# A change to a kernel

A Trainium2 kernel in Tile. Each change is traced through the code before it is run; then its result is given, and at the end why.

## The inputs

From the reference program:

~~~python
D_MODEL = 2048
BATCH = 1
SEQ = 256
DEPTH = 2
CHUNK = 64
EXPAND = 2
D_INNER = EXPAND * D_MODEL
HEAD_DIM = 128
N_HEADS = D_INNER // HEAD_DIM
N_LEFT_CHUNKS = 8
BAND = (N_LEFT_CHUNKS + 1) * CHUNK
REL_CLIP = 256
N_REL = 2 * REL_CLIP + 1
Q_BLOCK = 128
N_A_LAYERS = DEPTH // 2
N_B_LAYERS = DEPTH - N_A_LAYERS
EPS = 1e-6
NEG_INF = -1e30
kernel_name = "yoco_chunked_relbias_forgetting_attn"
_drawn_inputs = setup_inputs
def setup_inputs(seed: int = 0) -> dict:
    key = jax.random.key(seed)
    ks = jax.random.split(key, 16)
    f32 = jnp.float32
    d_scale = D_MODEL ** -0.5
    out_scale = 0.5 * D_INNER ** -0.5
    x = jax.random.normal(ks[0], (BATCH, SEQ, D_MODEL), f32)
    a_norm = 1.0 + 0.02 * jax.random.normal(ks[1], (N_A_LAYERS, D_MODEL), f32)
    a_w_in = d_scale * jax.random.normal(ks[2], (N_A_LAYERS, D_MODEL, 4 * D_INNER), f32)
    a_rel_bias = 0.1 * jax.random.normal(ks[3], (N_A_LAYERS, N_HEADS, N_REL), f32)
    a_w_out = out_scale * jax.random.normal(ks[4], (N_A_LAYERS, D_INNER, D_MODEL), f32)
    kv_norm = 1.0 + 0.02 * jax.random.normal(ks[5], (D_MODEL,), f32)
    kv_w = d_scale * jax.random.normal(ks[6], (D_MODEL, 2 * D_INNER), f32)
    f_w = d_scale * jax.random.normal(ks[7], (D_MODEL, N_HEADS), f32)
    f_b = jnp.linspace(1.0, 5.0, N_HEADS, dtype=f32) + 0.1 * jax.random.normal(ks[8], (N_HEADS,), f32)
    b_norm = 1.0 + 0.02 * jax.random.normal(ks[9], (N_B_LAYERS, D_MODEL), f32)
    b_w_in = d_scale * jax.random.normal(ks[10], (N_B_LAYERS, D_MODEL, 2 * D_INNER), f32)
    b_w_out = out_scale * jax.random.normal(ks[11], (N_B_LAYERS, D_INNER, D_MODEL), f32)
    final_norm = 1.0 + 0.02 * jax.random.normal(ks[12], (D_MODEL,), f32)
    return {"x": x, "a_norm": a_norm, "a_w_in": a_w_in, "a_rel_bias": a_rel_bias,
            "a_w_out": a_w_out, "kv_norm": kv_norm, "kv_w": kv_w, "f_w": f_w,
            "f_b": f_b, "b_norm": b_norm, "b_w_in": b_w_in, "b_w_out": b_w_out,
            "final_norm": final_norm}
def setup_inputs(seed=0):
    import zlib
    import numpy as np
    out = dict(_drawn_inputs(seed))
    spreads = {}
    factors = {'a_norm': 8.0,
     'a_rel_bias': 8.0,
     'kv_norm': 8.0,
     'f_w': 2.932,
     'b_norm': 8.0,
     'final_norm': 2.903}
    for name, (base, spread) in spreads.items():
        noise = np.random.default_rng([zlib.crc32(name.encode()), seed]).standard_normal(out[name].shape)
        drawn = base * np.exp(spread * noise) if base else spread * noise
        out[name] = __import__('jax').numpy.asarray(drawn.astype(out[name].dtype))
    for name, factor in factors.items():
        out[name] = (out[name] * factor).astype(out[name].dtype)
    return out
~~~

## The kernel

This version passes the check below.

~~~python
import numpy as np
from contextlib import ExitStack
import concourse.bass as bass
import concourse.tile as tile
from concourse import mybir
from concourse.masks import make_identity
from concourse._compat import with_exitstack
F32 = mybir.dt.float32
F32R = mybir.dt.float32r
AF = mybir.ActivationFunctionType
OP = mybir.AluOpType
AX = mybir.AxisListType
P = 128
S = 256
NT = S // P
D = 2048
DI = 4096
H = 32
DH = 128
CHUNK = 64
REL = 256
NREL = 2 * REL + 1
EPS = 1e-6
NEG = -1e30
SCALE = DH ** -0.5
KD = D // P
KI = DI // P
HG = 2
NG = H // HG
GC = HG * DH
UN = 512
KB = 2
SQ = 32
NQ = P // SQ
RAW = 3
SPLIT = 4
DEPTH = 3
LATE = 8
KEPT = 5
BIG = 8
TERMS = 8
QK_STEPS = {0: 1, 6: 1, 7: 2}
PV_STEPS = {0: 1, 6: 1, 7: 2}
B1_STEPS = {0: 1, 6: 1, 7: 2}
B2_STEPS = {0: 1, 6: 1, 7: 2}
XT_STEPS = {0: 1, 5: 1, 6: 1, 7: 1, 8: 1}
LAST_STEPS = {0: 1, 5: 1, 6: 1, 7: 1, 8: 1, 12: 1, 13: 1, 14: 1}
def r32(ap):
    return ap.bitcast(F32)
@with_exitstack
def trunk(ctx, tc, x, x_t, a_norm, a_w_in, a_rel, a_w_out, kv_norm, kv_w, f_w, f_b,
          b_norm, b_w_in, b_w_out, final_norm, out):
    nc = tc.nc
    pe, act, dve, pool, sp = nc.tensor, nc.scalar, nc.vector, nc.gpsimd, nc.sync
    const = ctx.enter_context(tc.tile_pool(name="const", bufs=1))
    big = ctx.enter_context(tc.tile_pool(name="big", bufs=16))
    stream = ctx.enter_context(tc.tile_pool(name="stream", bufs=3))
    att = ctx.enter_context(tc.tile_pool(name="att", bufs=1))
    small = ctx.enter_context(tc.tile_pool(name="small", bufs=2))
    ps_acc = ctx.enter_context(tc.tile_pool(name="ps_acc", bufs=4, space=bass.MemoryType.PSUM))
    ps_at = ctx.enter_context(tc.tile_pool(name="ps_at", bufs=4, space=bass.MemoryType.PSUM))
    dram = ctx.enter_context(tc.tile_pool(name="dram", bufs=1, space=bass.MemoryType.DRAM))
    def bank(name):
        return ps_at.tile([P, 512], F32, name=name, tag="at")
    def big_tile(shape, dt, name):
        return big.tile(shape, dt, name=name, tag="big")
    xf = x.rearrange("b (t p) d -> p (b t) d", p=P)
    of = out.rearrange("b (t p) d -> p (b t) d", p=P)
    ident = const.tile([P, P], F32, name="ident")
    make_identity(nc, ident)
    gain = const.tile([P, 3 * KD], F32, name="gain")
    warm = const.tile([P, 1], F32, name="warm")
    pool.memset(warm, 0.0)
    act.activation(warm, warm, AF.Exp)
    def load_gains(norms, k0, eng):
        n = len(norms) * KD
        grow = small.tile([2 * KD, P], F32, name=f"grow{k0}", tag="grow", bufs=1)
        for i, g in enumerate(norms):
            eng.dma_start(out=grow[i * KD:(i + 1) * KD, :], in_=g.rearrange("(k p) -> k p", p=P))
        ps = bank(f"gain_ps{k0}")
        pe.transpose(ps[:, :n], grow[:n], ident[:n, :n])
        return dve.tensor_copy(gain[:, k0:k0 + n], ps[:, :n])
    gain_a = load_gains([a_norm], 0, act)
    GA, GKV, GB = 0, KD, 2 * KD
    def rstd_of(ssq, name):
        v = small.tile([P, NT], F32, name=f"v_{name}", tag="rs_v")
        dve.tensor_scalar(v, ssq, 1.0 / D, EPS, op0=OP.mult, op1=OP.add)
        sd = small.tile([P, NT], F32, name=f"sd_{name}", tag="rs_sd")
        act.activation(sd, v, AF.Sqrt)
        y = small.tile([P, NT], F32, name=f"y_{name}", tag="rs_y")
        dve.reciprocal(y, sd)
        r = const.tile([P, NT], F32, name=f"rstd_{name}")
        e = small.tile([P, NT], F32, name=f"e_{name}", tag="rs_e")
        dve.tensor_mul(e, y, y)
        dve.tensor_mul(e, e, v)
        dve.tensor_scalar(e, e, -0.5, 1.5, op0=OP.mult, op1=OP.add)
        dve.tensor_mul(r, y, e)
        hr = const.tile([P, NT], F32, name=f"half_{name}")
        dve.tensor_scalar(hr, r, 0.5, None, op0=OP.mult)
        return r, hr
    class Stat:
        def __init__(self, name, n):
            self.hi = [big_tile([P, BIG, S], F32R, name=f"{name}h{i}") for i in range(n // BIG)]
            self.lo = [big_tile([P, BIG, S], F32R, name=f"{name}l{i}") for i in range(n // BIG)]
        def h(self, k):
            return self.hi[k // BIG][:, k % BIG, :]
        def l(self, k):
            return self.lo[k // BIG][:, k % BIG, :]
    def advance(side, n=1):
        if side is not None:
            for _ in range(n):
                next(side, None)
    def finish(side):
        advance(side, 99)
    made = []
    def split_x(dst, src_ps, k, g0, like=lambda v: v):
        hi, lo = like(dst.h(k)), like(dst.l(k))
        gk = gain[:, g0 + k:g0 + k + 1]
        made.append(act.activation(hi, src_ps, AF.Copy, scale=gk))
        dve.scalar_tensor_tensor(lo, src_ps, gk, r32(hi), op0=OP.mult, op1=OP.subtract)
    def x_to_T(src, k0, outs):
        banks = []
        for c in range(0, 4, 2):
            ps = bank(f"xT_{k0 + c}")
            for i in range(2):
                for t in range(NT):
                    pe.transpose(ps[:, i * S + t * P:i * S + (t + 1) * P],
                                 src[t][:, (c + i) * P:(c + i + 1) * P], ident)
            banks.append(ps)
        for c in range(4):
            for dst, g0 in outs:
                split_x(dst, banks[c // 2][:, c % 2 * S:(c % 2 + 1) * S], k0 + c, g0)
            yield
    done = []
    def mm3(acc, lhs, k, t, hi, lo, nk):
        ts = slice(t * P, (t + 1) * P)
        pe.matmul(acc[t], lhs.h(k)[:, ts], hi, start=k == 0, stop=False)
        pe.matmul(acc[t], lhs.h(k)[:, ts], lo, start=False, stop=False)
        done.append(pe.matmul(acc[t], lhs.l(k)[:, ts], hi, start=False, stop=k == nk - 1))
    class Feed:
        def __init__(self, specs):
            self.todo = ((spec, b) for spec in specs for b in range(spec["nk"] // KB))
            self.ready = []
            self.his, self.splits = [], []
        def load(self, spec, b):
            raw = stream.tile([P, KB, UN], F32, name=f"{spec['name']}_raw{b}", tag="raw", bufs=RAW)
            sp.dma_start(out=raw, in_=spec["w"][b])
            return raw
        def begin(self):
            spec, b = next(self.todo, (None, 0))
            return spec and (spec, b, self.load(spec, b))
        def prepare(self, begun=None):
            begun = begun or self.begin()
            if not begun:
                return
            spec, b, raw = begun
            nm, h = spec["name"], b - (spec["nk"] // KB - spec["late"])
            if 0 <= h < spec["kept"]:
                both = big_tile([P, 2, KB, UN], F32R, f"{nm}_keep{b}")
                hi, lo = both[:, 0], both[:, 1]
            else:
                hi = stream.tile([P, KB, UN], F32R, name=f"{nm}_hi{b}", tag="hi", bufs=SPLIT)
                lo = stream.tile([P, KB, UN], F32R, name=f"{nm}_lo{b}", tag="lo", bufs=SPLIT)
            self.his.append(act.activation(hi, raw, AF.Copy))
            self.splits.append(dve.tensor_sub(lo, raw, r32(hi)))
            self.ready.append((hi, lo))
        def fill(self):
            while len(self.ready) <= DEPTH:
                n = len(self.ready)
                self.prepare()
                if len(self.ready) == n:
                    break
        def get(self):
            self.fill()
            return self.ready.pop(0)
    def spec(name, w, nk, late=0, kept=0):
        return dict(name=name, w=w, nk=nk, late=late, kept=kept)
    specs = []
    for g in range(NG):
        specs.append(spec(f"aqk{g}", a_w_in[2 * g], KD))
        specs.append(spec(f"avg{g}", a_w_in[2 * g + 1], KD))
    for u in range(4):
        specs.append(spec(f"ao{u}", a_w_out[u], KI))
    for g in range(NG):
        specs.append(spec(f"bkv{g}", kv_w[g], KD))
        specs.append(spec(f"bqg{g}", b_w_in[g], KD))
    for u in range(4):
        last = u == 3
        specs.append(spec(f"bo{u}", b_w_out[u], KI, LATE if last else 0, KEPT if last else 0))
    feed = Feed(specs)
    order = iter(specs)
    def unit(lhs):
        sp_ = next(order)
        nk, nb = sp_["nk"], sp_["nk"] // KB
        acc = [ps_acc.tile([P, UN], F32, name=f"{sp_['name']}_acc{t}", tag="acc") for t in range(NT)]
        held = []
        for b in range(nb):
            hi, lo = feed.get()
            hold = b >= nb - sp_["late"]
            if hold:
                held.append((b, hi, lo))
            for j in range(KB):
                for t in range(1 if hold else NT):
                    mm3(acc, lhs, b * KB + j, t, hi[:, j], lo[:, j], nk)
            yield acc
        for b, hi, lo in held:
            for j in range(KB):
                mm3(acc, lhs, b * KB + j, 1, hi[:, j], lo[:, j], nk)
    def turn(src, n, name):
        y = att.tile([P, NQ, n, SQ], F32, name=f"{name}Y", tag="Y")
        dve.transpose(y, src.rearrange("p n (j u) -> p j n u", u=SQ))
        z = att.tile([P, NQ, n, SQ], F32, name=f"{name}Z", tag="Z")
        for i in range(NQ):
            for j in range(NQ):
                pool.dma_start(out=z[j * SQ:(j + 1) * SQ, i], in_=y[i * SQ:(i + 1) * SQ, j])
        return z
    def evac_scaled(acc, c0, c1, rs, dst):
        for t in range(NT):
            act.activation(dst[:, t], acc[t][:, c0:c1], AF.Copy, scale=rs[:, t:t + 1])
    def split(srcs, tag):
        n, nt = len(srcs), srcs[0].shape[1]
        hi = att.tile([P, n, nt * P], F32R, name=f"{tag}h", tag=f"{tag}h")
        lo = att.tile([P, n, nt * P], F32R, name=f"{tag}l", tag=f"{tag}l")
        for k, src in enumerate(srcs):
            h, l = (v[:, k].rearrange("p (t i u) -> p t i u", t=nt, u=SQ) for v in (hi, lo))
            act.activation(h, src, AF.Copy)
            dve.tensor_sub(l, src, r32(h))
        return hi, lo
    def dot3(out_, a, b, stop=True):
        pe.matmul(out_, a[0], b[0], start=True, stop=False)
        pe.matmul(out_, a[0], b[1], start=False, stop=False)
        pe.matmul(out_, a[1], b[0], start=False, stop=stop)
    def attention(g, bias1, bias0, qk, vg, half, ocat):
        z = turn(qk.rearrange("p t (c d) -> p (t c) d", d=DH), NT * 2 * HG, "qk")
        qkT = z.rearrange("p i (t c) u -> p c t i u", t=NT)
        yield
        kh, kl = split([qkT[:, HG + i] for i in range(HG)], "wide")
        qh, ql = split([qkT[:, i, 1:] for i in range(HG)], "q1")
        q0 = att.tile([P, HG, P], F32, name="q0", tag="oT")
        act.activation(q0.rearrange("p h (i u) -> p h i u", u=SQ),
                       qkT[:, :HG, 0], AF.Copy)
        yield
        s1p = bank("s1p")[:, :].rearrange("p (i s) -> p i s", i=HG)
        s0p = bank("s0p")[:, :HG * P].rearrange("p (i s) -> p i s", i=HG)
        for i in range(HG):
            dot3(s1p[:, i], (qh[:, i], ql[:, i]), (kh[:, i], kl[:, i]))
        for i in range(HG):
            pe.matmul(s0p[:, i], q0[:, i], qkT[:, HG + i, 0], start=True, stop=True)
        NB = 1 + NT
        sg = att.tile([P, HG * NB + NT * HG, P], F32, name="sg", tag="R")
        sv = sg[:, :HG * NB].rearrange("p (i c) k -> p i (c k)", i=HG)
        nm = small.tile([P, NT, HG], F32, name="nm")
        sm = small.tile([P, NT, HG], F32, name="sm")
        for t, sp_, s_, bias in ((1, s1p, sv[:, :, P:], bias1), (0, s0p, sv[:, :, :P], bias0)):
            dve.scalar_tensor_tensor(s_, sp_, SCALE, bias, op0=OP.mult, op1=OP.add)
            dve.tensor_reduce(nm[:, t], s_, axis=AX.X, op=OP.max, negate=True)
            for i in range(HG):
                act.activation(s_[:, i], s_[:, i], AF.Exp, bias=nm[:, t, i:i + 1],
                               accum_out=sm[:, t, i:i + 1])
            if t:
                yield
        yield
        c = small.tile([P, NT, HG], F32, name="csc")
        dve.reciprocal(c, sm)
        dve.tensor_mul(c, c, half[:, :, None].to_broadcast([P, NT, HG]))
        (vh, vl, v1), gs = vg()
        for t in range(NT):
            for i in range(HG):
                act.activation(sg[:, HG * NB + t * HG + i], gs[:, t, i * DH:(i + 1) * DH], AF.Copy,
                               scale=c[:, t, i:i + 1])
        z = turn(sg, HG * NB + NT * HG, "sg")
        pT = z[:, :, :HG * NB].rearrange("p i (h c) u -> p h c i u", h=HG)
        gT = z[:, :, HG * NB:].rearrange("p i (t h) u -> p h t i u", t=NT)
        yield
        ph, pl = split([pT[:, i, :NT] for i in range(HG)], "wide")
        yield
        op = bank("op").rearrange("p (i s) -> p i s", i=HG)
        for i in range(HG):
            cols = slice(i * DH, (i + 1) * DH)
            dot3(op[:, i], (vh[:, cols], vl[:, cols]), (ph[:, i], pl[:, i]), False)
            pe.matmul(op[:, i, P:], v1[:, cols], pT[:, i, NT], start=False, stop=True)
        yield
        oT = att.tile([P, HG, S], F32, name="oT", tag="oT")
        for i in range(HG):
            dve.tensor_mul(*(v[:, i].rearrange("p (t i u) -> p t i u", t=NT, u=SQ) for v in (oT, op)), gT[:, i])
        h0 = g * HG
        hi = ocat.hi[h0 // BIG][:, h0 % BIG:h0 % BIG + HG, :]
        lo = ocat.lo[h0 // BIG][:, h0 % BIG:h0 % BIG + HG, :]
        act.activation(hi, oT, AF.Copy)
        dve.tensor_sub(lo, oT, r32(hi))
        yield
    def v_split(acc, c0, rs):
        hi = att.tile([P, GC], F32R, name="vh")
        lo = att.tile([P, GC], F32R, name="vl")
        v1 = att.tile([P, GC], F32, name="v1")
        src = acc[0][:, c0:c0 + GC]
        act.activation(hi, src, AF.Copy, scale=rs[:, 0:1])
        dve.scalar_tensor_tensor(lo, src, rs[:, 0:1], r32(hi), op0=OP.mult, op1=OP.subtract)
        act.activation(v1, acc[1][:, c0:c0 + GC], AF.Copy, scale=rs[:, 1:2])
        return hi, lo, v1
    def rows(n, name):
        return att.tile([P, NT, n], F32, name=name, tag="R")
    def gate_from(acc, c0, half):
        gs = att.tile([P, NT, GC], F32, name="gs")
        for t in range(NT):
            th = gs[:, t]
            act.activation(th, acc[t][:, c0:c0 + GC], AF.Tanh, scale=half[:, t:t + 1])
            dve.scalar_tensor_tensor(gs[:, t], th, 1.0, acc[t][:, c0:c0 + GC], op0=OP.add, op1=OP.mult)
        return gs
    xT = Stat("xT", KD)
    xr = [big_tile([P, BIG, S], F32, name=f"xr{i}") for i in range(KD // BIG)]
    xs = [big_tile([P, D], F32, name=f"x{t}") for t in range(NT)]
    ssq = const.tile([P, NT, 4], F32, name="ssq")
    def load_xT(k0, k1):
        sp.dma_start(out=xr[k0 // BIG][:, k0 % BIG:k0 % BIG + k1 - k0], in_=x_t[:, k0:k1])
    def split_xT(k0, k1):
        for k in range(k0, k1):
            split_x(xT, xr[k // BIG][:, k % BIG], k, GA)
    def norm_a():
        junk = att.tile([P, UN], F32, name="junk", tag="tb")
        for q in range(4):
            cs = slice(q * UN, (q + 1) * UN)
            for t in range(NT):
                dve.scalar_tensor_tensor(junk, xs[t][:, cs], 1.0, xs[t][:, cs],
                                         op0=OP.mult, op1=OP.mult, accum_out=ssq[:, t, q:q + 1])
        tot = const.tile([P, NT], F32, name="tot")
        dve.tensor_reduce(tot, ssq, axis=AX.X, op=OP.add)
        return rstd_of(tot, "a")
    def first():
        for k in range(4, KD, 2):
            split_xT(k, k + 2)
            yield
        for t in range(NT):
            sp.dma_start(out=xs[t], in_=xf[:, t])
        yield
    with tc.issue_after(gain_a.ins):
        load_xT(0, 2)
        raw0 = feed.begin()
        load_xT(2, 4)
        split_xT(0, 1)
        with tc.issue_after(made[-1].ins):
            feed.prepare(raw0)
        split_xT(1, 2)
        raw1 = feed.begin()
        load_xT(4, 8)
        split_xT(2, 4)
        feed.prepare(raw1)
        feed.prepare()
        load_xT(8, 12)
        feed.prepare()
        load_xT(12, 16)
    ahead = first()
    oA = Stat("oA", KI)
    def side_a(g, accs):
        tb = att.tile([P, HG, S], F32, name="tb", tag="tb")
        for lo_, hi_, c0 in ((0, CHUNK, CHUNK), (CHUNK, P, 0)):
            sp.dma_start(out=tb[lo_:hi_, :, c0:], in_=bass.AP(
                tensor=a_rel.tensor, offset=a_rel.offset + g * HG * NREL + REL + 1 - P + lo_ + c0,
                ap=[[1, hi_ - lo_], [NREL, HG], [1, S - c0]]))
        pool.memset(tb[:CHUNK, :, :CHUNK], NEG)
        bias1 = tb[:, :, ::-1]
        bias0 = tb[:, :, P - 1::-1]
        qk = rows(UN, "qk")
        evac_scaled(accs["qk"], 0, UN, rsA, qk)
        yield
        def vg():
            return accs["v"], accs["g"]
        yield from attention(g, bias1, bias0, qk, vg, halfA, oA)
    def close_vg(accs):
        accs["v"] = v_split(accs["vg"], 0, rsA)
        accs["g"] = gate_from(accs["vg"], GC, halfA)
    def drive(gen, side, steps, at=None, do=None):
        acc = None
        for i, acc in enumerate(gen):
            advance(side, steps.get(i, 0))
            if i == at:
                do()
        return acc
    prev = None
    for g in range(NG):
        accs = {}
        accs["qk"] = drive(unit(xT),
                           prev if g else ahead, PV_STEPS if g else {i: 1 for i in range(7)})
        if g == 0:
            load_gains([kv_norm, b_norm], KD, sp)
            with tc.issue_after(feed.splits[6].ins):
                rsA, halfA = norm_a()
        finish(prev)
        prev = side_a(g, accs)
        advance(prev)
        accs["vg"] = drive(unit(xT), prev, QK_STEPS)
        close_vg(accs)
    x1d = dram.tile([P, NT, D], F32, name="x1d")
    ssq1 = const.tile([P, NT, 4], F32, name="ssq1")
    xkv = Stat("xkv", KD)
    xb = Stat("xb", KD)
    def x1_to_T(xin, u):
        z = turn(xin.rearrange("p t (c d) -> p (t c) d", d=P), NT * 4, "xin")
        xinT = z.rearrange("p i (t c) u -> p c t i u", t=NT)
        yield
        for i in range(4):
            for dst, g0 in ((xkv, GKV), (xb, GB)):
                for t in range(NT):
                    split_x(dst, xinT[:, i, t], u * 4 + i, g0,
                            lambda v: v[:, t * P:(t + 1) * P].rearrange("p (i u) -> p i u", u=SQ))
            yield
    def xin_loader(src, cs):
        held = []
        def load():
            held.append(att.tile([P, NT, UN], F32, name="xin", tag="R"))
            sp.dma_start(out=held[0], in_=src[:, :, cs])
        return load, held
    for u in range(4):
        cs = slice(u * UN, (u + 1) * UN)
        load, xin = xin_loader(xf, cs)
        acc = drive(unit(oA), prev, XT_STEPS if u else PV_STEPS, 8, load)
        finish(prev)
        xin = xin[0]
        prev = None
        for t in range(NT):
            dve.tensor_add(xin[:, t], acc[t], xin[:, t])
            sp.dma_start(out=x1d[:, t, cs], in_=xin[:, t])
        if u < 3:
            prev = x1_to_T(xin, u)
        else:
            finish(x_to_T([xin[:, t] for t in range(NT)], u * 4, [(xkv, GKV), (xb, GB)]))
        for t in range(NT):
            act.activation(att.tile([P, UN], F32, name="junk", tag="tb"), xin[:, t], AF.Square, accum_out=ssq1[:, t, u:u + 1])
    tot1 = const.tile([P, NT], F32, name="tot1")
    dve.tensor_reduce(tot1, ssq1, axis=AX.X, op=OP.add)
    rsB, halfB = rstd_of(tot1, "b")
    fw = att.tile([P, KD, H], F32, name="fw", tag="tb")
    sp.dma_start(out=fw, in_=f_w.rearrange("(k p) h -> p k h", p=P))
    fwh = att.tile([P, KD, H], F32R, name="fwh", tag="wideh")
    fwl = att.tile([P, KD, H], F32R, name="fwl", tag="widel")
    act.activation(fwh, fw, AF.Copy)
    dve.tensor_sub(fwl, fw, r32(fwh))
    fb = const.tile([P, H], F32, name="fb")
    sp.dma_start(out=fb, in_=bass.AP(tensor=f_b.tensor, offset=f_b.offset, ap=[[0, P], [1, H]]))
    cum = const.tile([P, NT, H], F32, name="cum")
    cumd = dram.tile([H, S], F32, name="cumd")
    def forget():
        zp = bank("zp")[:H, :S]
        for k in range(KD):
            pe.matmul(zp, fwh[:, k], xkv.h(k), start=k == 0, stop=False)
            pe.matmul(zp, fwl[:, k], xkv.h(k), start=False, stop=False)
            pe.matmul(zp, fwh[:, k], xkv.l(k), start=False, stop=k == KD - 1)
        zT = const.tile([H, S], F32, name="cTs")
        act.activation(zT, zp, AF.Copy)
        yield
        ps = bank("fps")
        for t in range(NT):
            pe.transpose(ps[:, t * H:(t + 1) * H], zT[:, t * P:(t + 1) * P], ident[:H, :H])
        n = NT * H
        wt = att.tile([P, 6, n], F32, name="f_work", tag="tb")
        w = {nm: wt[:, i] for i, nm in enumerate(("z", "a", "e", "s", "s2", "q"))}
        w["l"] = const.tile([P, n], F32, name="f_l")
        for t in range(NT):
            dve.scalar_tensor_tensor(w["z"][:, t * H:(t + 1) * H], ps[:, t * H:(t + 1) * H],
                                     rsB[:, t:t + 1], fb, op0=OP.mult, op1=OP.add)
        dve.scalar_tensor_tensor(w["a"], w["z"], -1.0, w["z"], op0=OP.mult, op1=OP.max)
        act.activation(w["e"], w["a"], AF.Exp, scale=-1.0)
        dve.tensor_scalar(w["s2"], w["e"], 2.0, None, op0=OP.add)
        dve.reciprocal(w["s"], w["s2"])
        dve.tensor_mul(w["s"], w["s"], w["e"])
        dve.tensor_mul(w["s2"], w["s"], w["s"])
        dve.tensor_scalar(w["q"], w["s2"], 1.0 / (2 * TERMS + 1), None, op0=OP.mult)
        for i in range(TERMS - 1, 0, -1):
            dve.scalar_tensor_tensor(w["q"], w["q"], 1.0 / (2 * i + 1), w["s2"], op0=OP.add, op1=OP.mult)
        dve.scalar_tensor_tensor(w["q"], w["q"], 1.0, w["s"], op0=OP.add, op1=OP.mult)
        dve.tensor_scalar(w["a"], w["z"], 0.0, None, op0=OP.min)
        dve.scalar_tensor_tensor(w["l"], w["q"], -2.0, w["a"], op0=OP.mult, op1=OP.add)
        yield
        triu = att.tile([P, P], F32, name="triu", tag="vh")
        pool.memset(triu, 1.0)
        pool.affine_select(out=triu, in_=triu, compare_op=OP.is_ge, fill=0.0, base=0,
                           pattern=[[1, P]], channel_multiplier=-1)
        ones = att.tile([P, P], F32, name="ones", tag="vl")
        pool.memset(ones, 1.0)
        cp = bank("cp")
        for t in range(NT):
            for c in range(t + 1):
                pe.matmul(cp[:, t * H:(t + 1) * H], triu if c == t else ones, w["l"][:, c * H:(c + 1) * H],
                          start=c == 0, stop=c == t)
        dve.tensor_copy(cum, cp[:, :n].rearrange("p (t h) -> p t h", t=NT))
        yield
        cT = bank("cT")
        for t in range(NT):
            pe.transpose(cT[:H, t * P:(t + 1) * P], cum[:, t], ident)
        dve.tensor_copy(zT, cT[:H, :S])
        sp.dma_start(out=cumd, in_=zT)
        yield
    oB = Stat("oB", KI)
    def side_b(g, accs):
        cb = att.tile([P, HG, S], F32, name="cb", tag="tb")
        sp.dma_start(out=cb, in_=bass.AP(tensor=cumd.tensor, offset=cumd.offset + g * HG * S,
                                           ap=[[0, P], [S, HG], [1, S]]))
        d0 = att.tile([P, HG, P], F32, name="d0")
        for i in range(HG):
            h = g * HG + i
            act.activation(d0[:, i], cb[:, i, :P], AF.Identity, bias=cum[:, 0, h:h + 1], scale=-1.0)
            act.activation(cb[:, i], cb[:, i], AF.Identity, bias=cum[:, 1, h:h + 1], scale=-1.0)
        for ap in (cb[:, :, P:], d0):
            pool.affine_select(out=ap, in_=ap, compare_op=OP.is_ge, fill=NEG, base=0,
                               pattern=[[0, HG], [-1, P]], channel_multiplier=1)
        qk = rows(UN, "qk")
        evac_scaled(accs["kv"], 0, GC, rsB, qk[:, :, GC:])
        v = v_split(accs["kv"], GC, rsB)
        evac_scaled(accs["qg"], 0, GC, rsB, qk[:, :, :GC])
        gs = gate_from(accs["qg"], GC, halfB)
        yield
        yield from attention(g, cb, d0, qk, lambda: (v, gs), halfB, oB)
    prev = None
    fg = forget()
    for g in range(NG):
        accs = {}
        accs["kv"] = drive(unit(xkv), prev, B1_STEPS)
        accs["qg"] = drive(unit(xb),
                           prev if g else fg, B2_STEPS if g else {1: 1, 2: 1, 4: 1, 6: 1})
        finish(prev)
        prev = side_b(g, accs)
        advance(prev, 1)
    gfin = big_tile([P, D], F32, name="gfin")
    sp.dma_start(out=gfin, in_=bass.AP(tensor=final_norm.tensor, offset=final_norm.offset, ap=[[0, P], [1, D]]))
    ssq2 = const.tile([P, NT, 4], F32, name="ssq2")
    xg = [big_tile([P, D], F32, name=f"xg{t}") for t in range(NT)]
    def residual(acc, xin, u, t):
        cs = slice(u * UN, (u + 1) * UN)
        dve.tensor_add(xin[:, t], acc[t], xin[:, t])
        act.activation(att.tile([P, UN], F32, name="junk", tag="tb"), xin[:, t], AF.Square,
                       accum_out=ssq2[:, t, u:u + 1])
        dve.scalar_tensor_tensor(xg[t][:, cs], xin[:, t], -0.5, gfin[:, cs], op0=OP.mult, op1=OP.mult)
    part = const.tile([P, NT], F32, name="part")
    def norm_head():
        dve.tensor_reduce(part, ssq2[:, :, :3], axis=AX.X, op=OP.add)
        dve.tensor_scalar(part, part, 1.0 / D, EPS, op0=OP.mult, op1=OP.add)
    def finish_tile(t):
        w = small.tile([P, 5], F32, name=f"fin{t}", tag="fin")
        v, sd, y, e, r = (w[:, i:i + 1] for i in range(5))
        dve.tensor_scalar(v, ssq2[:, t, 3:4], 1.0 / D, part[:, t:t + 1], op0=OP.mult, op1=OP.add)
        act.activation(sd, v, AF.Sqrt)
        dve.reciprocal(y, sd)
        dve.scalar_tensor_tensor(e, y, v, y, op0=OP.mult, op1=OP.mult)
        dve.scalar_tensor_tensor(r, e, -3.0, y, op0=OP.add, op1=OP.mult)
        for u in range(4):
            cs = slice(u * UN, (u + 1) * UN)
            if u % 2:
                act.activation(xg[t][:, cs], xg[t][:, cs], AF.Copy, scale=r)
            else:
                dve.tensor_scalar(xg[t][:, cs], xg[t][:, cs], r, None, op0=OP.mult)
            sp.dma_start(out=of[:, t, cs], in_=xg[t][:, cs])
    for u in range(4):
        load, xin = xin_loader(x1d, slice(u * UN, (u + 1) * UN))
        last = u == 3
        acc = drive(unit(oB), prev, LAST_STEPS, 9, load)
        finish(prev)
        xin = xin[0]
        prev = None
        for t in range(NT):
            residual(acc, xin, u, t)
            if u == 2 and t == 1:
                norm_head()
            if last:
                finish_tile(t)
_INS = ["x", "x_t", "a_norm", "a_w_in", "a_rel_bias", "a_w_out", "kv_norm", "kv_w", "f_w", "f_b",
        "b_norm", "b_w_in", "b_w_out", "final_norm"]
def _units(w, starts):
    k = w.shape[0] // P
    out = []
    for parts in starts:
        n = UN // len(parts)
        cols = np.concatenate([w[:, c:c + n] for c in parts], axis=1)
        out.append(cols.reshape(k // KB, KB, P, UN).transpose(0, 2, 1, 3))
    return np.ascontiguousarray(np.stack(out))
def kernel(**inputs):
    import concourse.bacc as bacc
    from concourse.bass_utils import run_bass_kernel_spmd
    given = {n: np.asarray(a) for n, a in inputs.items()}
    for name in ("a_norm", "a_w_in", "a_rel_bias", "a_w_out", "b_norm", "b_w_in", "b_w_out"):
        given[name] = given[name].reshape(given[name].shape[1:])
    given["x_t"] = given["x"].reshape(S, KD, P).transpose(2, 1, 0)
    pairs = [[i * DI + g * GC, (i + 1) * DI + g * GC] for g in range(NG) for i in (0, 2)]
    given["a_w_in"] = _units(given["a_w_in"], pairs)
    for name in ("kv_w", "b_w_in"):
        given[name] = _units(given[name], pairs[::2])
    for name in ("a_w_out", "b_w_out"):
        given[name] = _units(given[name], [[u * UN] for u in range(4)])
    nc = bacc.Bacc("TRN2", target_bir_lowering=False, num_devices=1)
    arrays, args = {}, []
    for name in _INS:
        a = np.ascontiguousarray(given[name])
        arrays[f"in_{name}"] = a
        args.append(nc.dram_tensor(f"in_{name}", a.shape, mybir.dt.from_np(a.dtype), kind="ExternalInput").ap())
    o = nc.dram_tensor("out_0", (1, S, D), F32, kind="ExternalOutput").ap()
    with tile.TileContext(nc) as tc:
        trunk(tc, *args, o)
    r = run_bass_kernel_spmd(nc, [arrays], core_ids=[0])
    return r.results[0]["out_0"]
~~~

## The check

Each version is built for the chip and then run in the instruction-level simulator with its race detector on. The run must end, and the outputs must be finite and agree with the reference within bounds. A version can fail by a data race, a semaphore race, a deadlock, NaN or inf, wrong values, a read of memory that it has not written, or a refusal by the build. The simulator fills memory that was never written with NaN and refuses most reads of bytes that still belong to an earlier tile. Tile gives a tile its slot at its first write; tiles of one tag take their slots in the order in which the code first writes them, while other ready work may be reordered; a deadlock over slots is found when the kernel is built. The race detector takes semaphore waits and drains, with what follows from them, as order. Queue order serves between TensorE's matmuls and transposes, except in the row-tile case below; on another engine it does not order a compute instruction's write after an earlier compute instruction's read, whatever the distance. It also counts as data races, when nothing orders them, two engines on one PSUM bank and 32-partition quadrant, reads included; two matmuls from different row tiles of one tiling mode into one bank and quadrant; and two Pool instructions in which different Q7 cores both read or both write the same 16 partitions, the cores being counted from each operand's start partition. A wait on an engine's compute instruction covers its earlier compute instructions. Most reads of SBUF or PSUM bytes last written under another tensor's name are refused, padding included.

## Change 1, to the kernel above

~~~diff
--- before.py
+++ after.py
@@ -7,6 +7,7 @@
 from concourse._compat import with_exitstack
 F32 = mybir.dt.float32
 F32R = mybir.dt.float32r
+BF16 = mybir.dt.bfloat16
 AF = mybir.ActivationFunctionType
 OP = mybir.AluOpType
 AX = mybir.AxisListType
@@ -39,17 +40,16 @@
 KEPT = 5
 BIG = 8
 TERMS = 8
+HEAT = 9
+WAIT = 8
 QK_STEPS = {0: 1, 6: 1, 7: 2}
 PV_STEPS = {0: 1, 6: 1, 7: 2}
 B1_STEPS = {0: 1, 6: 1, 7: 2}
 B2_STEPS = {0: 1, 6: 1, 7: 2}
-XT_STEPS = {0: 1, 5: 1, 6: 1, 7: 1, 8: 1}
-LAST_STEPS = {0: 1, 5: 1, 6: 1, 7: 1, 8: 1, 12: 1, 13: 1, 14: 1}
 def r32(ap):
     return ap.bitcast(F32)
 @with_exitstack
-def trunk(ctx, tc, x, x_t, a_norm, a_w_in, a_rel, a_w_out, kv_norm, kv_w, f_w, f_b,
-          b_norm, b_w_in, b_w_out, final_norm, out):
+def trunk(ctx, tc, x, x_t, gains, a_w_in, a_rel, a_w_out, kv_w, f_w, f_b, b_w_in, b_w_out, final_norm, out):
     nc = tc.nc
     pe, act, dve, pool, sp = nc.tensor, nc.scalar, nc.vector, nc.gpsimd, nc.sync
     const = ctx.enter_context(tc.tile_pool(name="const", bufs=1))
@@ -69,18 +69,14 @@
     ident = const.tile([P, P], F32, name="ident")
     make_identity(nc, ident)
     gain = const.tile([P, 3 * KD], F32, name="gain")
-    warm = const.tile([P, 1], F32, name="warm")
-    pool.memset(warm, 0.0)
-    act.activation(warm, warm, AF.Exp)
-    def load_gains(norms, k0, eng):
-        n = len(norms) * KD
-        grow = small.tile([2 * KD, P], F32, name=f"grow{k0}", tag="grow", bufs=1)
-        for i, g in enumerate(norms):
-            eng.dma_start(out=grow[i * KD:(i + 1) * KD, :], in_=g.rearrange("(k p) -> k p", p=P))
-        ps = bank(f"gain_ps{k0}")
-        pe.transpose(ps[:, :n], grow[:n], ident[:n, :n])
-        return dve.tensor_copy(gain[:, k0:k0 + n], ps[:, :n])
-    gain_a = load_gains([a_norm], 0, act)
+    act.dma_start(out=gain, in_=gains)
+    def heat(n):
+        z = const.tile([P, P + UN], BF16, name="zeros")
+        dve.memset(z, 0.0)
+        ps = bank("heat")
+        for i in range(n):
+            pe.matmul(ps, z[:, :P], z[:, P:], start=i == 0, stop=i == n - 1)
+    heat(HEAT)
     GA, GKV, GB = 0, KD, 2 * KD
     def rstd_of(ssq, name):
         v = small.tile([P, NT], F32, name=f"v_{name}", tag="rs_v")
@@ -112,11 +108,13 @@
                 next(side, None)
     def finish(side):
         advance(side, 99)
-    made = []
-    def split_x(dst, src_ps, k, g0, like=lambda v: v):
+    def split_x(dst, src_ps, k, g0, like=lambda v: v, by_dve=False):
         hi, lo = like(dst.h(k)), like(dst.l(k))
         gk = gain[:, g0 + k:g0 + k + 1]
-        made.append(act.activation(hi, src_ps, AF.Copy, scale=gk))
+        if by_dve:
+            dve.tensor_scalar(hi, src_ps, gk, None, op0=OP.mult)
+        else:
+            act.activation(hi, src_ps, AF.Copy, scale=gk)
         dve.scalar_tensor_tensor(lo, src_ps, gk, r32(hi), op0=OP.mult, op1=OP.subtract)
     def x_to_T(src, k0, outs):
         banks = []
@@ -138,22 +136,25 @@
         pe.matmul(acc[t], lhs.h(k)[:, ts], lo, start=False, stop=False)
         done.append(pe.matmul(acc[t], lhs.l(k)[:, ts], hi, start=False, stop=k == nk - 1))
     class Feed:
-        def __init__(self, specs):
-            self.todo = ((spec, b) for spec in specs for b in range(spec["nk"] // KB))
-            self.ready = []
-            self.his, self.splits = [], []
-        def load(self, spec, b):
+        def __init__(self, todo):
+            self.todo = iter(todo)
+            self.ready, self.loaded = [], []
+            self.splits = []
+        def load(self, spec, b, first):
             raw = stream.tile([P, KB, UN], F32, name=f"{spec['name']}_raw{b}", tag="raw", bufs=RAW)
-            sp.dma_start(out=raw, in_=spec["w"][b])
+            for j in range(KB) if first else [slice(None)]:
+                sp.dma_start(out=raw[:, j], in_=spec["w"][b][:, j])
             return raw
-        def begin(self):
+        def begin(self, first=False):
             spec, b = next(self.todo, (None, 0))
-            return spec and (spec, b, self.load(spec, b))
-        def prepare(self, begun=None):
-            begun = begun or self.begin()
-            if not begun:
+            if spec:
+                self.loaded.append((spec, b, self.load(spec, b, first)))
+        def prepare(self, ahead=True, parts=(slice(None),)):
+            if not self.loaded:
+                self.begin()
+            if not self.loaded:
                 return
-            spec, b, raw = begun
+            spec, b, raw = self.loaded.pop(0)
             nm, h = spec["name"], b - (spec["nk"] // KB - spec["late"])
             if 0 <= h < spec["kept"]:
                 both = big_tile([P, 2, KB, UN], F32R, f"{nm}_keep{b}")
@@ -161,9 +162,15 @@
             else:
                 hi = stream.tile([P, KB, UN], F32R, name=f"{nm}_hi{b}", tag="hi", bufs=SPLIT)
                 lo = stream.tile([P, KB, UN], F32R, name=f"{nm}_lo{b}", tag="lo", bufs=SPLIT)
-            self.his.append(act.activation(hi, raw, AF.Copy))
-            self.splits.append(dve.tensor_sub(lo, raw, r32(hi)))
+            for j in parts:
+                act.activation(hi[:, j], raw[:, j], AF.Copy)
+                self.splits.append(dve.tensor_sub(lo[:, j], raw[:, j], r32(hi[:, j])))
             self.ready.append((hi, lo))
+            while ahead and len(self.loaded) < RAW:
+                n = len(self.loaded)
+                self.begin()
+                if len(self.loaded) == n:
+                    break
         def fill(self):
             while len(self.ready) <= DEPTH:
                 n = len(self.ready)
@@ -175,37 +182,70 @@
             return self.ready.pop(0)
     def spec(name, w, nk, late=0, kept=0):
         return dict(name=name, w=w, nk=nk, late=late, kept=kept)
-    specs = []
+    def whole(spec):
+        return [(spec, b) for b in range(spec["nk"] // KB)]
+    qkvg, todo = [], []
     for g in range(NG):
-        specs.append(spec(f"aqk{g}", a_w_in[2 * g], KD))
-        specs.append(spec(f"avg{g}", a_w_in[2 * g + 1], KD))
-    for u in range(4):
-        specs.append(spec(f"ao{u}", a_w_out[u], KI))
+        qkvg.append(spec(f"aqk{g}", a_w_in[2 * g], KD))
+        qkvg.append(spec(f"avg{g}", a_w_in[2 * g + 1], KD))
+    ao = [spec(f"ao{u}", a_w_out[u], KI) for u in range(4)]
+    for sp_ in qkvg + ao:
+        todo += whole(sp_)
     for g in range(NG):
-        specs.append(spec(f"bkv{g}", kv_w[g], KD))
-        specs.append(spec(f"bqg{g}", b_w_in[g], KD))
-    for u in range(4):
-        last = u == 3
-        specs.append(spec(f"bo{u}", b_w_out[u], KI, LATE if last else 0, KEPT if last else 0))
-    feed = Feed(specs)
-    order = iter(specs)
-    def unit(lhs):
-        sp_ = next(order)
-        nk, nb = sp_["nk"], sp_["nk"] // KB
-        acc = [ps_acc.tile([P, UN], F32, name=f"{sp_['name']}_acc{t}", tag="acc") for t in range(NT)]
-        held = []
-        for b in range(nb):
+        qkvg.append(spec(f"bkv{g}", kv_w[g], KD))
+        qkvg.append(spec(f"bqg{g}", b_w_in[g], KD))
+    bo = [spec(f"bo{u}", b_w_out[u], KI, LATE if u == 3 else 0, KEPT if u == 3 else 0) for u in range(4)]
+    for sp_ in qkvg[2 * NG:]:
+        todo += whole(sp_)
+    ao_order = [i for sp_ in ao for i in whole(sp_)]
+    bo_order = [i for sp_ in bo for i in whole(sp_)]
+    bo_order.insert(KI // P // KB + WAIT, bo_order.pop(KI // P // KB - 1))
+    todo += bo_order
+    feed = Feed(todo)
+    order = iter(qkvg)
+    class Unit:
+        def __init__(self, lhs, sp_):
+            self.lhs, self.nk, self.late = lhs, sp_["nk"], sp_["late"]
+            self.acc = [ps_acc.tile([P, UN], F32, name=f"{sp_['name']}_acc{t}", tag="acc") for t in range(NT)]
+            self.held, self.left = [], self.nk // KB
+        def step(self, b):
             hi, lo = feed.get()
-            hold = b >= nb - sp_["late"]
+            hold = b >= self.nk // KB - self.late
             if hold:
-                held.append((b, hi, lo))
+                self.held.append((b, hi, lo))
             for j in range(KB):
                 for t in range(1 if hold else NT):
-                    mm3(acc, lhs, b * KB + j, t, hi[:, j], lo[:, j], nk)
-            yield acc
-        for b, hi, lo in held:
-            for j in range(KB):
-                mm3(acc, lhs, b * KB + j, 1, hi[:, j], lo[:, j], nk)
+                    mm3(self.acc, self.lhs, b * KB + j, t, hi[:, j], lo[:, j], self.nk)
+            self.left -= 1
+            if not self.left:
+                for b, hi, lo in self.held:
+                    for j in range(KB):
+                        mm3(self.acc, self.lhs, b * KB + j, 1, hi[:, j], lo[:, j], self.nk)
+    def unit(lhs):
+        u = Unit(lhs, next(order))
+        for b in range(u.nk // KB):
+            u.step(b)
+            yield u.acc
+    def project(lhs, order, begun, closed, sides):
+        units = {}
+        for sp_, b in order:
+            u = int(sp_["name"][-1])
+            if u not in units:
+                units[u] = Unit(lhs, sp_)
+            units[u].step(b)
+            begun(u, b)
+            for side, steps in sides:
+                if steps:
+                    steps[0] -= 1
+                    while steps and steps[0] <= 0:
+                        next(side, None)
+                        steps.pop(0)
+            if not units[u].left:
+                more = closed(u, units[u].acc)
+                if more:
+                    sides.append(more)
+        for side, _ in sides:
+            finish(side)
     def turn(src, n, name):
         y = att.tile([P, NQ, n, SQ], F32, name=f"{name}Y", tag="Y")
         dve.transpose(y, src.rearrange("p n (j u) -> p j n u", u=SQ))
@@ -311,11 +351,11 @@
     xr = [big_tile([P, BIG, S], F32, name=f"xr{i}") for i in range(KD // BIG)]
     xs = [big_tile([P, D], F32, name=f"x{t}") for t in range(NT)]
     ssq = const.tile([P, NT, 4], F32, name="ssq")
-    def load_xT(k0, k1):
-        sp.dma_start(out=xr[k0 // BIG][:, k0 % BIG:k0 % BIG + k1 - k0], in_=x_t[:, k0:k1])
-    def split_xT(k0, k1):
+    def load_xT(k0, k1, eng=sp):
+        eng.dma_start(out=xr[k0 // BIG][:, k0 % BIG:k0 % BIG + k1 - k0], in_=x_t[:, k0:k1])
+    def split_xT(k0, k1, by_dve=False):
         for k in range(k0, k1):
-            split_x(xT, xr[k // BIG][:, k % BIG], k, GA)
+            split_x(xT, xr[k // BIG][:, k % BIG], k, GA, by_dve=by_dve)
     def norm_a():
         junk = att.tile([P, UN], F32, name="junk", tag="tb")
         for q in range(4):
@@ -333,22 +373,23 @@
         for t in range(NT):
             sp.dma_start(out=xs[t], in_=xf[:, t])
         yield
-    with tc.issue_after(gain_a.ins):
-        load_xT(0, 2)
-        raw0 = feed.begin()
-        load_xT(2, 4)
-        split_xT(0, 1)
-        with tc.issue_after(made[-1].ins):
-            feed.prepare(raw0)
-        split_xT(1, 2)
-        raw1 = feed.begin()
-        load_xT(4, 8)
-        split_xT(2, 4)
-        feed.prepare(raw1)
-        feed.prepare()
-        load_xT(8, 12)
-        feed.prepare()
-        load_xT(12, 16)
+    load_xT(0, 2, act)
+    feed.begin(True)
+    load_xT(2, 4)
+    feed.begin()
+    split_xT(0, 1, True)
+    feed.prepare(False, range(KB))
+    split_xT(1, 2, True)
+    load_xT(4, 8)
+    feed.begin()
+    split_xT(2, 4)
+    feed.prepare(False)
+    feed.begin()
+    load_xT(8, 12)
+    feed.prepare(False)
+    feed.begin()
+    load_xT(12, 16)
+    feed.prepare()
     ahead = first()
     oA = Stat("oA", KI)
     def side_a(g, accs):
@@ -369,12 +410,10 @@
     def close_vg(accs):
         accs["v"] = v_split(accs["vg"], 0, rsA)
         accs["g"] = gate_from(accs["vg"], GC, halfA)
-    def drive(gen, side, steps, at=None, do=None):
+    def drive(gen, side, steps):
         acc = None
         for i, acc in enumerate(gen):
             advance(side, steps.get(i, 0))
-            if i == at:
-                do()
         return acc
     prev = None
     for g in range(NG):
@@ -382,7 +421,6 @@
         accs["qk"] = drive(unit(xT),
                            prev if g else ahead, PV_STEPS if g else {i: 1 for i in range(7)})
         if g == 0:
-            load_gains([kv_norm, b_norm], KD, sp)
             with tc.issue_after(feed.splits[6].ins):
                 rsA, halfA = norm_a()
         finish(prev)
@@ -404,28 +442,29 @@
                     split_x(dst, xinT[:, i, t], u * 4 + i, g0,
                             lambda v: v[:, t * P:(t + 1) * P].rearrange("p (i u) -> p i u", u=SQ))
             yield
-    def xin_loader(src, cs):
-        held = []
-        def load():
-            held.append(att.tile([P, NT, UN], F32, name="xin", tag="R"))
-            sp.dma_start(out=held[0], in_=src[:, :, cs])
-        return load, held
-    for u in range(4):
-        cs = slice(u * UN, (u + 1) * UN)
-        load, xin = xin_loader(xf, cs)
-        acc = drive(unit(oA), prev, XT_STEPS if u else PV_STEPS, 8, load)
-        finish(prev)
-        xin = xin[0]
-        prev = None
+    xins = {}
+    def load_xin(src, u):
+        xins[u] = att.tile([P, NT, UN], F32, name="xin", tag="R")
+        sp.dma_start(out=xins[u], in_=src[:, :, u * UN:(u + 1) * UN])
+    def ao_begun(u, b):
+        if b == 11:
+            load_xin(xf, u)
+    def ao_closed(u, acc):
+        cs, xin = slice(u * UN, (u + 1) * UN), xins.pop(u)
         for t in range(NT):
             dve.tensor_add(xin[:, t], acc[t], xin[:, t])
             sp.dma_start(out=x1d[:, t, cs], in_=xin[:, t])
+        more = None
         if u < 3:
-            prev = x1_to_T(xin, u)
+            more = x1_to_T(xin, u)
+            next(more)
         else:
             finish(x_to_T([xin[:, t] for t in range(NT)], u * 4, [(xkv, GKV), (xb, GB)]))
         for t in range(NT):
-            act.activation(att.tile([P, UN], F32, name="junk", tag="tb"), xin[:, t], AF.Square, accum_out=ssq1[:, t, u:u + 1])
+            act.activation(att.tile([P, UN], F32, name="junk", tag="tb"), xin[:, t], AF.Square,
+                           accum_out=ssq1[:, t, u:u + 1])
+        return more and (more, [7, 1, 1, 1])
+    project(oA, ao_order, ao_begun, ao_closed, [(prev, [1, 7, 1, 1])])
     tot1 = const.tile([P, NT], F32, name="tot1")
     dve.tensor_reduce(tot1, ssq1, axis=AX.X, op=OP.add)
     rsB, halfB = rstd_of(tot1, "b")
@@ -548,22 +587,21 @@
                 act.activation(xg[t][:, cs], xg[t][:, cs], AF.Copy, scale=r)
             else:
                 dve.tensor_scalar(xg[t][:, cs], xg[t][:, cs], r, None, op0=OP.mult)
-            sp.dma_start(out=of[:, t, cs], in_=xg[t][:, cs])
-    for u in range(4):
-        load, xin = xin_loader(x1d, slice(u * UN, (u + 1) * UN))
-        last = u == 3
-        acc = drive(unit(oB), prev, LAST_STEPS, 9, load)
-        finish(prev)
-        xin = xin[0]
-        prev = None
+            (act if u % 2 else sp).dma_start(out=of[:, t, cs], in_=xg[t][:, cs])
+    def bo_begun(u, b):
+        if b == (11 if u else 14):
+            load_xin(x1d, u)
+    def bo_closed(u, acc):
+        xin = xins.pop(u)
         for t in range(NT):
             residual(acc, xin, u, t)
             if u == 2 and t == 1:
                 norm_head()
-            if last:
+            if u == 3:
                 finish_tile(t)
-_INS = ["x", "x_t", "a_norm", "a_w_in", "a_rel_bias", "a_w_out", "kv_norm", "kv_w", "f_w", "f_b",
-        "b_norm", "b_w_in", "b_w_out", "final_norm"]
+    project(oB, bo_order, bo_begun, bo_closed, [(prev, [1, 6, 1, 1, 1, 7, 1, 1])])
+_INS = ["x", "x_t", "gains", "a_w_in", "a_rel_bias", "a_w_out", "kv_w", "f_w", "f_b", "b_w_in", "b_w_out",
+        "final_norm"]
 def _units(w, starts):
     k = w.shape[0] // P
     out = []
@@ -578,6 +616,8 @@
     given = {n: np.asarray(a) for n, a in inputs.items()}
     for name in ("a_norm", "a_w_in", "a_rel_bias", "a_w_out", "b_norm", "b_w_in", "b_w_out"):
         given[name] = given[name].reshape(given[name].shape[1:])
+    norms = np.stack([given[n].reshape(KD, P) for n in ("a_norm", "kv_norm", "b_norm")])
+    given["gains"] = norms.transpose(2, 0, 1).reshape(P, 3 * KD)
     given["x_t"] = given["x"].reshape(S, KD, P).transpose(2, 1, 0)
     pairs = [[i * DI + g * GC, (i + 1) * DI + g * GC] for g in range(NG) for i in (0, 2)]
     given["a_w_in"] = _units(given["a_w_in"], pairs)
~~~

### Trace

1. Hunks in order.
- `BF16`, `HEAT = 9`, `WAIT = 8` added; `XT_STEPS`, `LAST_STEPS` removed.
- `trunk` takes `gains`; `warm` and `load_gains` go; `gain` comes by `act.dma_start`; `heat` adds a bf16 const tile `zeros` and one bank of tag `at`.
- `split_x` gains `by_dve`, a DVE write of the F32R `hi`.
- `Feed` gains a `loaded` list that runs up to `RAW` ahead (tag `raw`, 3 slots), and per-`j` loads and splits.
- `todo` is explicit; `bo_order` is reordered; `Unit` and `project` drive tag `acc` (4 slots) and the side generators.
- `load_xT` takes an engine; the prologue is reordered.
- `drive` loses `at`/`do`; the second `load_gains` goes.
- The ao loop becomes `project` with steps `[1, 7, 1, 1]` and `[7, 1, 1, 1]`; xin (tag `R`, 1 slot) loads at `b == 11`.
- Odd output stores move to `act`; the bo loop becomes `project` with `[1, 6, 1, 1, 1, 7, 1, 1]`.
- The host builds `gains`.

2. Gains. `norms` is (3, KD, P); `transpose(2, 0, 1).reshape(P, 48)` puts norm i, chunk k at column 16i + k, matching `GA, GKV, GB = 0, KD, 2 * KD`. One fp32 to fp32 DMA writes all 48 columns, with no cast. The removed blocks carried only `issue_after` queue hints; the data dependency on `gain` is now on the DMA.

3. `heat`. `dve.memset(z, 0.0)` covers all 640 columns. `z[:, :P]` is 128 x 128, `z[:, P:]` is 128 x 512, the output is 512 fp32, one bank. `start=i == 0` opens the group, and later users of that slot open with `start=True`. SBUF: +1280 bytes, minus 512 for `grow` and the `warm` tile. The exact total depends on padding and is not formed here.

4. `by_dve`. DVE already writes F32R in `dve.tensor_sub(lo, ...)`; here `tensor_scalar` writes `hi` from SBUF `xr` with an fp32 pointer scalar, all starting at partition 0. The next DVE instruction reads `r32(hi)`, the same tile, so Tile tracks the read-after-write and places the wait. `lo` is computed against whatever `hi` holds, so the sum stays exact.

5. Can the feed deadlock on `raw`? Prologue: raw0 (two DMAs, j = 0, 1, both halves written), raw1, prepare 0 (both j), raw2, prepare 1, raw3, prepare 2, raw4, prepare 3 with ahead: raw5, raw6, so `loaded` = [4, 5, 6] and `ready` = [0..3]. raw(n+3) needs the split of raw n, traced just before it. With 3 loaded and 3 slots nothing waits on a later-traced reader. `hi`/`lo` with 4 slots: `fill` makes `ready` 4 long, so hi(n+3) takes the slot of hi(n-1), whose matmuls are already traced. `feed.splits[6]` still exists, shifted by one entry.

6. `bo_order`. `KI // P // KB` = 4096 // 128 // 2 = 16. `pop(15)` removes (bo0, 15); `insert(24, ...)` acts on the shortened list, where 0..14 are bo0 b0..14 and 15..23 are bo1 b0..8. So the order is bo0 0..14, bo1 0..8, (bo0, 15) at position 24, bo1 9..15, bo2, bo3. `todo += bo_order` follows the insert, so the feed delivers weights in that order. `int(sp_["name"][-1])` gives u. `start=k == 0` and `stop=k == nk - 1` still fall on the first and last traced block of each unit. bo0 and bo1 hold 4 `acc` tiles in separate banks. Are bo0's slots free? The kv and qg accumulators of g = 15 are evacuated in `advance(prev, 1)` before the loop. bo2 starts at position 32, after bo0 closed at 24; bo3 starts at 48, after bo1 closed at 31.

7. ao side schedule, `[1, 7, 1, 1]`. `side_a` yields: S0, then attention Y1 (turn), Y2 (splits), Y3, Y4 (softmax), Y5 (sg turn), Y6 (p split), Y7 (op matmuls), Y8 (ocat write). `advance(prev)` takes S0; `QK_STEPS` sums to 4 and takes Y1..Y4. Four remain. Countdown: position 0 fires Y5; 7 counts down over positions 1..7, firing Y6 at 7; Y7 at 8; Y8 at 9. Heads 30, 31 of `oA` are read at b = 15, after 9. The load at b = 11 takes `R` after `sg`, whose last reader, the transpose, is at position 0.

8. `x1_to_T`. `next(more)` traces the turn at close. The four remaining yields fire at positions 6, 7, 8, 9 of the next unit, each writing chunk `u * 4 + i`. The `Square` readers of xin are traced in `ao_closed`, so `R` is free for the next load at b = 11. `Y`/`Z` of unit u are released by position 9 of unit u+1, before the next close. For u = 3 `more` is None and `x_to_T` runs whole; all 16 chunks of `xkv`, `xb` are written before `forget`.

9. bo side schedule. `advance(prev, 1)` took S0, leaving Y1..Y8; the list has 8 entries. Firing positions: 0 (Y1), 6 (Y2), 7 (Y3), 8 (Y4), 9 (Y5), then 7 counts over 10..16, so Y6 at 16, Y7 at 17, Y8 at 18. Which matmul reads chunks 30, 31 of `oB` first? (bo0, 15) at position 24, after 18. bo0 b14 reads chunks 28, 29, finished by `finish(prev)` in trip g = 15. bo1 b0..8 read chunks 0..17. No unwritten read results.

10. Tag `R` in bo. qk is released after Y1, `sg` is written at Y3 and read by the turn at position 9. xin0 loads at (bo0, 14), position 14, and is read at close, position 24. Y6..Y8 use `wide`, `oT` and a bank, not `R`. xin1 loads at (bo1, 11): b9 is 25, b10 is 26, b11 is 27, after xin0's `residual`. xin2 at 43 follows close 31; xin3 at 59 follows close 47. The SP queue: xin0's DMA waits for `sg`'s release, traced earlier, so the raw loads behind it cannot close a cycle. `junk` on tag `tb` at 24 follows `cb`, last read at Y3.

11. bo3 holding. `late` = 8: b = 8..15 held; h = b - 8 < 5 keeps b = 8..12 in `big`; b = 13..15 use 3 of the 4 `hi` slots, and the feed is exhausted. The held t = 1 matmuls run inside the last `step`, before `bo_closed`. The `big` allocations keep the same traced sequence, except that the ao chunk writes still begin in unit u+1; live tiles at the end are at most oB (8), gfin, xg (2), keep (5) = 16. `gfin` at its DMA meets xkv, xb (8 tiles, readers traced) and oB. `norm_head` at u = 2, t = 1 follows closes 0, 1, 2 in that order.

12. DMAs on `act`. The Trainium skill, "DMA: Bandwidth & Descriptors", gives ACT as a hardware-descriptor queue for plain copies. The stores write disjoint column ranges of `of`, each after the `Copy` into `xg`, a tracked read-after-write.

13. Weighing. No certain fault appeared. The riskiest new access is the read of `oB` chunks 30, 31 with bo0 and bo1 open together; the `insert` puts it at position 24, six positions after Y8. Residual risks are the SBUF growth of step 3 and the F32R `tensor_scalar` output. The forecast is a pass.

Verdict before the run: it passes the check (chance of passing: 80 in 100).

### Result

The version read memory that it had not written, or went out of bounds.

~~~text
RuntimeError: Attempt to read data for sbuf tensor oBh3_8183 (id: 1400) accessed memory that's potentially conflicting with
  - oAh3_155 (line 66, id: 36)
~~~

## Trying a fix

The read goes through `oBh3_8183` (id 1400) and meets bytes last written as `oAh3_155` (id 36). `oBh3` holds heads 24 to 31. Heads 24 to 29 are written inside the g loop; heads 30 and 31 come only from the last step of the g = 15 side. `[1, 6, 1, 1, 1, 7, 1, 1]` fires at positions 0, 6, 7, 8, 9, 16, 17, 18, so (bo0, 12) to (bo0, 14) already read the tile while two of its heads still carry `oA` data. In traced order (bo0, 15) follows at 24, so the count alone shows no early read; the message names no instruction, and the late pair is only the likely place. The repair has to write heads 30 and 31 of `oBh3` before any block reads them. Shortening the side list does that and keeps the reordered blocks; the `oA` list already ends at position 9.

~~~diff
--- before.py
+++ after.py
@@ -600,5 +600,5 @@
             if u == 3:
                 finish_tile(t)
-    project(oB, bo_order, bo_begun, bo_closed, [(prev, [1, 6, 1, 1, 1, 7, 1, 1])])
+    project(oB, bo_order, bo_begun, bo_closed, [(prev, [1, 4, 1, 1, 1, 2, 1, 1])])
 _INS = ["x", "x_t", "gains", "a_w_in", "a_rel_bias", "a_w_out", "kv_w", "f_w", "f_b", "b_w_in", "b_w_out",
         "final_norm"]
~~~

The eight steps now fire at positions 0, 4, 5, 6, 7, 9, 10 and 11, so heads 30 and 31 are written before (bo0, 12), the first block that reads `oBh3`. The list still has eight entries, `sg` is turned at 7 before `xin` takes tag `R` at 14, and no space is added. The main risk is that the early read has another origin, since the traced order looked sound already; the block order itself would then be next. Chance of passing: 42 in 100.

The patched version read memory that it had not written, or went out of bounds.

~~~text
RuntimeError: Attempt to read data for sbuf tensor oBh3_8183 (id: 1400) accessed memory that's potentially conflicting with
  - oAh3_155 (line 66, id: 36)
~~~

### A second try, on top of the first

The first try fell short: the message is unchanged, again `oBh3_8183` (id 1400) on bytes of `oAh3_155` (id 36), though all eight side steps were then traced by position 11, before (bo0, 12). The side's countdown was thus not the cause. Heads 24 to 29 are written by unchanged code in the g loop. What still differs from the passing kernel where `oB` is read is the order of the blocks: `bo_order.insert(KI // P // KB + WAIT, ...)` moves (bo0, 15) from position 15 to 24, behind nine blocks of bo1, and keeps both units open. That the reader is one of these matmuls is likely only, since the message names none. The repair has to give each `oB` unit its chunks in the passing kernel's order, so that one line of the change goes; `project`, the feed and the prologue stay.

~~~diff
--- before.py
+++ after.py
@@ -42,5 +42,4 @@
 TERMS = 8
 HEAT = 9
-WAIT = 8
 QK_STEPS = {0: 1, 6: 1, 7: 2}
 PV_STEPS = {0: 1, 6: 1, 7: 2}
@@ -200,5 +199,4 @@
     ao_order = [i for sp_ in ao for i in whole(sp_)]
     bo_order = [i for sp_ in bo for i in whole(sp_)]
-    bo_order.insert(KI // P // KB + WAIT, bo_order.pop(KI // P // KB - 1))
     todo += bo_order
     feed = Feed(todo)
~~~

The feed and `project` take bo0 to bo3 block by block, as in the passing kernel; the side ends at position 11, `xin` loads at 14, and bo0 closes at 15 before bo1 opens. No space is added and fewer `acc` tiles are live. The risk is large: the traced order was sound before this edit as well, so the early read may stem from the feed's deeper loading or the `oA` schedule, which stay. Chance of passing: 35 in 100.

The patched version passed the check.

The pass confirms that the moved block was at fault; the patched version was not run on a chip. It cures the fault but gives up the planned bo0/bo1 overlap. Try 1's "(bo0, 15) follows at 24" is false (16), so is "the first block that reads `oBh3`": (bo3, 15) reads at 8. Its "Shortening the side list does that" is false for the same reason, and `xin` loads at 15 there, not 14. Try 2 is wrong that the line moves (bo0, 15) "from position 15 to 24, behind nine blocks of bo1": it moves (bo3, 15) to 8. The traced order was therefore not sound before either try. Try 2's "not the cause" is too broad: its natural order reads at 15, so the shortened list stays necessary.

## Why change 1 failed

The code defines `KI = DI // P`, so `KI` is already 32 and `KI // P // KB` is 32 // 128 // 2 = 0. The line becomes `insert(8, pop(-1))`: (bo3, 15) moves to position 8, and (bo0, 15) runs at 16.

Block 15 reads rows 6 and 7 of `oB.hi[3]`. Group 15's `act.activation(hi, oT, AF.Copy)` was traced at 18, and at 11 after the first try, still behind position 8. In change 1 as first run, (bo0, 15) at 16 also came before the write at 18. A dependency holds back only a read traced after its write. The earlier kernel took its last step at 14, before block 15; the patched version writes at 11 and first reads those rows at 15.

A chip would be harmed too (not run). bo0 would add stale `oA` data, and bo3's later `start=k == 0` would overwrite its early t = 0 sum, as the Trainium skill, "PSUM — Partial Sum Buffer", states for a first matmul.

The trace in hindsight. Step 6 went wrong: "`KI // P // KB` = 4096 // 128 // 2 = 16". It took `KI` for `DI` without looking up `KI = DI // P`. The printed `Stat("oB", KI)` and `spec["nk"] // KB` also use `KI` as a chunk count of 32. Both tries took over the step's position 24.

Step 9 counted the firing positions correctly, Y8 at 18, but closed with "No unwritten read results" on the false order. Step 6 was also wrong that `start` falls on each unit's first traced block: bo3 opens with k = 30. Its account of the `acc` tiles is false too: bo0 and bo3, not bo0 and bo1, are open together, bo2 starts at 33, and bo3 starts at 8.

Step 10's positions shift: xin0 loads at 15, bo0 closes at 16. In step 11, bo3's block 15 is held from position 8. Its t = 1 matmuls are traced only at the end, so step 5's claim that hi(n+3) takes the slot of hi(n-1), "whose matmuls are already traced", fails from there on. Step 13 picked the right access and cleared it with the wrong number. In the patched version bo3's block 15 is again the last block.

To carry over. When a change reorders a schedule with computed `pop` and `insert` indices, evaluate each constant from its definition, since a `pop(-1)` raises no error. Then compare the position of each moved read with the position where its producer is traced.
